# A change to a kernel

A Trainium2 kernel in Tile. Each change is traced through the code before it is run; then its result is given, and at the end why.

## The inputs

From the reference program:

~~~python
D_MODEL = 1024
BATCH = 1
SEQ = 2048
DEPTH = 1
HEAD_DIM = 64
HEADS_PER_GROUP = 8
DILATION_GROUPS = ((128, 1), (512, 4), (2048, 16))
N_GROUPS = len(DILATION_GROUPS)
ATTN_QKV_WIDTH = N_GROUPS * HEADS_PER_GROUP * HEAD_DIM
ATTN_OUT_WIDTH = HEADS_PER_GROUP * HEAD_DIM
BAND_BLOCK = 128
ROPE_THETA = 10000.0
LRU_WIDTH = 1024
LRU_BLOCKS = 16
LRU_BLOCK_WIDTH = LRU_WIDTH // LRU_BLOCKS
CONV_WIDTH = 4
LRU_C = 8.0
N_BRANCHES = 2
SPLIT_SIZES = (ATTN_QKV_WIDTH, ATTN_QKV_WIDTH, ATTN_QKV_WIDTH, ATTN_OUT_WIDTH,
               LRU_WIDTH, LRU_WIDTH, N_BRANCHES * D_MODEL)
IN_WIDTH = sum(SPLIT_SIZES)
SPLIT_POINTS = [int(v) for v in np.cumsum(SPLIT_SIZES)[:-1]]
DEEPNORM_ALPHA = (2.0 * DEPTH) ** 0.25
DEEPNORM_BETA = (8.0 * DEPTH) ** -0.25
LN_EPS = 1e-5
NEG_INF = -1e30
kernel_name = "hybrid_dilated_attn_rglru_deepnorm"
~~~

The reference program's inputs, by name, type and shape:

~~~text
x: float32 [1, 2048, 1024]
w_in: float32 [1, 1024, 9216]
b_in: float32 [1, 9216]
conv_w: float32 [1, 4, 1024]
conv_b: float32 [1, 1024]
lru_wr: float32 [1, 16, 64, 64]
lru_br: float32 [1, 1024]
lru_wi: float32 [1, 16, 64, 64]
lru_bi: float32 [1, 1024]
lru_lambda: float32 [1, 1024]
w_attn_proj: float32 [1, 512, 1024]
w_lru_proj: float32 [1, 1024, 1024]
w_out: float32 [1, 1024, 1024]
b_out: float32 [1, 1024]
ln_gain: float32 [1, 1024]
ln_bias: float32 [1, 1024]
~~~

## The kernel

This version passes the check below. Parts that the changes do not touch are left out, as marked.

~~~python
from contextlib import ExitStack
import concourse.bass as bass
import concourse.tile as tile
from concourse import mybir
from concourse.masks import make_identity
from concourse._compat import with_exitstack
F32 = mybir.dt.float32
F32R = mybir.dt.float32r
AF = mybir.ActivationFunctionType
ALU = mybir.AluOpType
PSUM = bass.MemoryType.PSUM
DRAM = bass.MemoryType.DRAM
P = 128
S = 2048
D = 1024
KT = 8
NCH = 4
CH = 512
HP = 4
NEG = 1e30
ALPHA = 2.0 ** 0.25
EPS = 1e-5
FT_Q, FT_K, FT_V = 0, 12, 24
FT_GA, FT_U, FT_GL, FT_MA, FT_MB = 36, 40, 48, 56, 64
@with_exitstack
def hybrid_block_kernel(ctx: ExitStack, tc: tile.TileContext, a: dict, out: bass.AP):
    nc = tc.nc
    sp, act, dve, pool, pe = nc.sync, nc.scalar, nc.vector, nc.gpsimd, nc.tensor
    def flat(t):
        return t.bitcast(F32)
    dram = ctx.enter_context(tc.tile_pool(name="dram", bufs=1, space=DRAM))
    ga_scr = dram.tile([4 * P, S], F32, name="ga_scr")
    o_scr = [[dram.tile([P, S], F32, name=f"o_scr{g}{hp}") for hp in range(HP)] for g in range(3)]
    st_scr = dram.tile([S, 48], F32, name="st_scr")
    at_scr = dram.tile([4 * P, S], F32, name="at_scr")
    hb_scr = dram.tile([D, S], F32, name="hb_scr")
    mg_scr = dram.tile([2 * D, S], F32, name="mg_scr")
    yb_scr = dram.tile([D, S], F32, name="yb_scr")
    v_scr = [[dram.tile([S, 256], F32, name=f"v_scr{g}{j}") for j in range(2)] for g in range(3)]
    qk_scr = {(n, u): dram.tile([P, S], F32, name=f"{n}_scr{u}") for u in range(12) for n in ("qh", "ql", "k")}
    wl_scr = [dram.tile([P, 7, CH], F32, name=f"wl_scr{p}") for p in range(36)]
    wf_scr = [dram.tile([P, 12, P], F32, name=f"wf_scr{f}") for f in range(8)]
    wo_scr = [dram.tile([P, D], F32, name=f"wo_scr{k}") for k in range(8)]
    u_scr = [dram.tile([P, CH], F32, name=f"u_scr{i}") for i in range(8)]
    cst = ctx.enter_context(tc.tile_pool(name="cst", bufs=1))
    ident = cst.tile([P, P], F32, name="ident")
    make_identity(nc, ident)
    mask = cst.tile([P, 256], F32, name="mask")
    pool.memset(mask, 0.0)
# ... lines 50 to 53 left out
    b72 = cst.tile([P, 72], F32, name="b72")
    act.dma_start(b72, a["b_in"])
    bh = cst.tile([P, 72], F32, name="bh")
    bn = cst.tile([P, 72], F32, name="bn")
    lr = cst.tile([P, 8, 8], F32, name="lr")
    act.dma_start(lr, a["lru_vec"])
    brh = cst.tile([P, 2, 8], F32, name="brh")
    sp2 = cst.tile([P, 8], F32, name="sp2")
    X = ctx.enter_context(tc.tile_pool(name="X", bufs=1))
    def big(slot, shape, dt, name):
        return (Y if slot[0] == "Y" else Z if slot[0] == "Z" else X).tile(shape, dt, name=name, tag=slot)
    now = {"n": 0}
    late, pe_late = [], []
    def later(lag, fn):
        late.append((now["n"] + lag, fn))
    def pe_later(lag, fn):
        pe_late.append((now["n"] + lag, fn))
    def run(queue):
        due = [x for x in queue if x[0] <= now["n"]]
        queue[:] = [x for x in queue if x[0] > now["n"]]
        for _, fn in due:
            fn()
    E = mybir.EngineType
    ctx.enter_context(tc.manual_schedule(engines={E.PE, E.Activation, E.DVE, E.Pool, E.SP}))
    UNIT = {1: "A11", 2: "A12", 3: "S4", 4: "A22", 5: "S1", 6: "S2", 7: "S3"}
    BLK = {1: "B11", 2: "B21", 3: "B22", 4: "T4", 5: "T1", 6: "T2", 7: "T3"}
    XSLOT = {"B11": "X2", "B21": "X3", "T2": "X4", "T3": "X5", "T1": "X1", "T4": "X0", "B12": "X0", "B22": "XA"}
    PLAIN = [(fi, k, c) for c in range(2) for fi in range(2) for k in range(2)]
    MID, EDGE, FIRST = (1, 6, 7, 5, 2, 4, 3), (1, 2, 6, 7, 4, 5, 3), (1, 2, 3, 6, 7, 5, 4)
    stA = ctx.enter_context(ExitStack())
    sl_p = stA.enter_context(tc.tile_pool(name="sl_p", bufs=1))
    ps = stA.enter_context(tc.tile_pool(name="ps", bufs=2, space=PSUM))
    NS, NL = 32, 4
    TRACE = False
    vacant = list(range(NS))
    home = {}
    def take(name, dt=F32R):
        if not vacant:
            raise RuntimeError(f"no slot at {now['n']}: {[x[1].name if hasattr(x[1],'name') else x[1] for x in home.values()]} chains {len(chains)}")
        i = vacant.pop(0)
        t = sl_p.tile([P, CH], dt, tag=f"s{i}", name=name)
        home[id(t)] = (i, t)
        return t
    def give(*ts):
        for t in ts:
            vacant.append(home.pop(id(t))[0])
    def give_sent(*ts):
        for t in ts:
            later(2, lambda t=t: give(t))
    lo_vacant = list(range(NL))
    def take_lo(name):
        i = lo_vacant.pop(0)
        return i, sl_p.tile([P, 2, CH], F32R, tag=f"lo{i}", name=name)
    half_t = cst.tile([P, 1], F32, name="half_t")
    dve.memset(half_t, 0.5)
    one_t = cst.tile([P, 1], F32, name="one_t")
    dve.memset(one_t, 1.0)
    LEN = 2.75
    chains = []
    left = {}
    class Ask:
        def __init__(self, lag=1, need=0, keep=3, cond=None, **eng):
            self.lag, self.need, self.cond, self.eng = lag, need and need + keep, cond, eng
    def spend(**eng):
        for k, v in eng.items():
            left[k] = left.get(k, 0.0) - v
    def start_chain(gen, rank=0):
        chains.append([now["n"], next(gen), gen, now["n"] + rank])
        chains.sort(key=lambda ch: ch[3])
    def run_chains():
        for ch in list(chains):
            while True:
                t, ask, gen, rank = ch
                if now["n"] < t + ask.lag or len(vacant) < ask.need:
                    break
                if ask.cond and not ask.cond():
                    break
                if any(left[e] <= 0 for e in ask.eng):
                    break
                spend(**ask.eng)
                try:
                    ch[:] = [now["n"], next(gen), gen, rank]
# ... lines 136 to 138 left out
    XB = {}
    xr = {}
    def new_block(n):
        XB[n] = big(XSLOT[n], [P, 4, 2, CH], F32R, f"x{n}") if XSLOT[n] != "XA" else \
            sl_p.tile([P, 4, 2, CH], F32R, tag="XA", name=f"x{n}")
    def hi_lo(n, kk, src, eng=dve):
        t = XB[n][:, kk]
        act.activation(t[:, 0], src, AF.Copy)
        eng.tensor_tensor(out=t[:, 1], in0=src, in1=flat(t[:, 0]), op=ALU.subtract)
    def load_raw(b, c, kk, use=""):
        kx = kk + (4 if b[1] == "2" else 0)
        r = xr[use + b, kk] = take(f"x{use}{b}{c}{kk}", F32)
        sp.dma_start(r, a["xT"][:, kx, c * CH:(c + 1) * CH])
    def drop_raw(b, kk):
        give(xr.pop((b, kk)))
    def tt(eng, out, in0, in1, op):
        eng.tensor_tensor(out=out, in0=in0, in1=in1, op=op)
    U, LO, raw = {}, {}, {}
    def load_w(s, n):
        r = raw[s, n] = take(f"w{n}_{s}", F32)
        sp.dma_start(r.rearrange("p (k f) -> p k f", f=P), w_part(s, "A21" if n[0] == "S" else n))
    def w_part(s, n):
        f = plan[s][1][int(n[1]) - 1][0]
        k = 4 * (int(n[2]) - 1)
        return a["w_in"][f, :, k:k + 4, :]
    def added(s, n, x):
        t = raw[s, n].rearrange("p (k f) -> p k f", f=P)
        pool.dma_start(t, w_part(s, x), accum_op=ALU.add)
    def sums(s):
        def add(n, x, y):
            t = raw[s, n] = take(f"{n}_{s}", F32)
            tt(pool if plan[s][0] and n == "S4" else dve, t, raw[s, x], raw[s, y], ALU.add)
        if plan[s][0]:
            add("S1", "A21", "A22")
# ... lines 173 to 179 left out
    def sum3(s):
        t = raw[s, "S3"] = raw.pop((s, "A21"))
        tt(dve, t, t, raw[s, "A11"], ALU.add)
        spend(DVE=.9)
    def prep_w(s, j):
        n = units_of(s)[j]
        r = raw.pop((s, n))
        h = take(f"h{n}_{s}")
        act.activation(h, r, AF.Copy)
# ... lines 189 to 192 left out
        if plan[s][2] is None or not plan[s][0]:
            eng = pool if j % 2 == 0 and s not in (0, 1, len(seq)) else dve
            tt(eng, l, r, flat(h), ALU.subtract)
            if eng is pool:
                spend(POOL=1.55)
            else:
                spend(DVE=.93)
        give(r)
        U[s, n] = (h, l)
        if plan[s][2] and not plan[s][0] and (j % 2 or j == 6):
            jj = j - j % 2
            t = LO[s, j // 2][1][:, 0:j - jj + 1]
            later(2, lambda: sp.dma_start(wl_scr[plan[s][3]][:, jj:j + 1], flat(t)))
    def load_lo(s, j):
        t = LO[s, j // 2] = take_lo(f"l{j}_{s}")
        n = 1 if j == 6 else 2
        sp.dma_start(flat(t[1][:, 0:n]), wl_scr[plan[s][3]][:, j:j + n])
    def units_of(s):
        return ("A11", "A12", "A21", "A22") if plan[s][2] is None else [UNIT[p] for p in plan[s][2]]
    CS = {}
    def blocks(t, g):
        return t.rearrange("p (r j) -> p j r", r=4 if g == 1 else 16)
    def qk_chain(rw, f, c):
# ... lines 216 to 247 left out
        for t, part in ((hi, "qh"), (rp, "ql")):
            dst = qk_scr[part, u]
            if g == 2:
                sp.dma_start(dst.rearrange("p (r i) -> p r i", r=16)[:, :, 32 * c:32 * c + 32],
                             flat(t).rearrange("p (r i) -> p r i", r=16))
            else:
                sp.dma_start(dst[:, c * CH:(c + 1) * CH], flat(t))
        give_sent(hi, rp)
    vs_free = [sl_p.tile([P, 4, P], F32, name=f"vs{j}") for j in range(2)]
    tog = {"n": 0}
    def v_chain(vt, sgn, f, c):
        g, hp = divmod(f - FT_V, 4)
        st = {}
        def turn():
            tp = st["tp"] = ps.tile([P, 4, P], F32, tag="t", name=f"vtp{f}_{c}", bufs=2)
            for b in range(4):
                pe.transpose(tp[:, b, :], flat(vt)[:, b * P:(b + 1) * P], ident)
            give(vt)
        yield Ask(cond=lambda: tog["n"] < 2)
        tog["n"] += 1
        pe_later(2, turn)
        yield Ask(lag=3, cond=lambda: len(vs_free) > 0, ACT=.66)
        vs = vs_free.pop(0)
        act.activation(vs, st["tp"], AF.Copy, scale=sgn)
        tog["n"] -= 1
        yield Ask()
        dst = v_scr[g][hp // 2][c * CH:(c + 1) * CH, (hp % 2) * P:(hp % 2) * P + P]
        sp.dma_start(dst.rearrange("(b p) f -> p b f", p=P), vs)
        vs_free.append(vs)
    def store_chain(t, dst):
        yield Ask()
        sp.dma_start(dst, t)
        give_sent(t)
    def mg_chain(y, sgn, f, c, bank=None):
        i = f - FT_MA
        if bank is None:
            yield Ask(lag=0, ACT=.66)
        act.activation(y, y if bank is None else bank, AF.Tanh, scale=0.5 * sgn, bias=bh[:, f:f + 1])
        if now["n"] >= base[NQ - 1]:
            act.dma_start(mg_scr[i * P:(i + 1) * P, c * CH:(c + 1) * CH], y)
            give(y)
            return
        if base[len(seq) - 2] + 3 <= now["n"] < base[len(seq) + 2]:
            act.dma_start(mg_scr[i * P:(i + 1) * P, c * CH:(c + 1) * CH], y)
            yield Ask()
            give_sent(y)
            return
        yield Ask()
        sp.dma_start(mg_scr[i * P:(i + 1) * P, c * CH:(c + 1) * CH], y)
        give_sent(y)
    def silu_chain(y, sgn, f, c):
        yield Ask(lag=0, ACT=1.32, need=1)
        t = take(f"si{f}_{c}", F32)
        act.activation(t, y, AF.Tanh, scale=0.5 * sgn, bias=bh[:, f:f + 1])
        act.activation(y, y, AF.Identity, scale=0.5 * sgn, bias=bh[:, f:f + 1])
        yield Ask(DVE=.75)
        dve.scalar_tensor_tensor(out=y, in0=t, scalar=1.0, in1=y, op0=ALU.add, op1=ALU.mult)
        give(t)
        cs = slice(c * CH, (c + 1) * CH)
        if f < FT_U:
            i = f - FT_GA
            yield Ask()
            sp.dma_start(ga_scr[i * P:(i + 1) * P, cs], y)
            give_sent(y)
        else:
            i = f - FT_GL
            if c != 1 or i not in put_off:
                GLG[i, c] = y
                return
            yield Ask()
            sp.dma_start(hb_scr[i * P:(i + 1) * P, cs], y)
            give_sent(y)
    lrn = cst.tile([P, 4, 8], F32, name="lrn")
    ubs = sl_p.tile([P, 8, 5, 5], F32, name="ubs")
    hst = sl_p.tile([P, 8, 2], F32, name="hst")
    ub_free = [sl_p.tile([P, CH + 4], F32, name=f"ub{j}") for j in range(3)]
    GLG, GW = {}, {}
    begun, gated, done = ({i: 0 for i in range(8)} for _ in range(3))
    gate = {"busy": False, "live": 0}
    put_off = (0, 2, 4, 6)
    def lru(i, c, ub):
        nm = f"{i}_{c}"
        f = FT_U + i
        if c == 1 and i in put_off:
            yield Ask(lag=0, need=1, keep=1, cond=lambda: len(ub_free) > 1)
            ub = ub_free.pop(0)
            sp.dma_start(ub[:, 3:3 + CH], u_scr[i])
        bring_gw = c in ((0, 1) if i in put_off else (0, 2))
        if bring_gw:
            yield Ask(lag=0, need=1, keep=1)
            gr = take("gr" + nm, F32)
            sp.dma_start(gr[:, 0:P], a["wr"][i])
            sp.dma_start(gr[:, P:2 * P], a["wi"][i])
        if c == 1 and i in put_off:
            yield Ask(lag=4)
        yield Ask(lag=0, need=1, keep=6, cond=lambda: gate["live"] < 2 and begun[i] == c, ACT=1.3, DVE=2.7)
        gate["live"] += 1
        begun[i] += 1
        v = take("v" + nm, F32)
        act.activation(ub[:, 0:3], ubs[:, i, c, 0:3], AF.Copy)
        act.activation(v, ub[:, 0:CH], AF.Identity, scale=lrn[:, 0, i:i + 1], bias=lr[:, 4, i:i + 1])
        for j in range(1, 4):
            dve.scalar_tensor_tensor(out=v, in0=ub[:, j:j + CH], scalar=lrn[:, j, i:i + 1], in1=v,
                                     op0=ALU.mult, op1=ALU.add)
        act.activation(ubs[:, i, c + 1, 0:3], ub[:, CH:CH + 3], AF.Copy)
        ub_free.append(ub)
        if bring_gw:
            yield Ask(ACT=.4, DVE=.4, lag=2, need=1, keep=1)
            w = GW[i] = take("gw" + nm)
            act.activation(w[:, 0:2 * P], gr[:, 0:2 * P], AF.Copy)
            tt(dve, w[:, 2 * P:], gr[:, 0:2 * P], flat(w[:, 0:2 * P]), ALU.subtract)
            give(gr)
        yield Ask(lag=0, cond=lambda: gated[i] == c)
        gw = GW[i].rearrange("p (l j f) -> p l j f", l=2, j=2)
        yield Ask(need=2, keep=1, ACT=.66, DVE=.75)
        vh, vl = take("vh" + nm), take("vl" + nm)
        act.activation(vh, v, AF.Copy)
        tt(dve, vl, v, flat(vh), ALU.subtract)
        yield Ask(lag=2, cond=lambda: not gate["busy"])
        gate["busy"] = True
        pg = []
        def gates():
            for j in range(2):
                g = ps.tile([P, CH], F32, tag="g", name=f"g{j}{nm}", bufs=2)
                pe.matmul(g, gw[:, 0, j], vh, start=True, stop=False)
                pe.matmul(g, gw[:, 0, j], vl, start=False, stop=False)
                pe.matmul(g, gw[:, 1, j], vh, start=False, stop=True)
                pg.append(g)
            give(vh, vl)
            if c in ((0, 3) if i in put_off else (1, 3)):
                give(GW[i])
# ... lines 379 to 403 left out
        h = take("h" + nm, F32)
        dve.tensor_tensor_scan(out=h, data0=tr, data1=s, initial=hst[:, i, 0:1], op0=ALU.mult, op1=ALU.add)
        dve.tensor_copy(hst[:, i, 0:1], h[:, CH - 1:CH])
        done[i] = c + 1
        gate["live"] -= 1
        give(tr, s)
        if c == 1 and i in put_off:
            yield Ask(lag=0, need=1, keep=3)
            g = GLG[i, 1] = take("glg" + nm, F32)
            sp.dma_start(g, hb_scr[i * P:(i + 1) * P, CH:2 * CH])
            yield Ask(lag=2)
        yield Ask(POOL=1.4, cond=lambda: (i, c) in GLG)
        g = GLG.pop((i, c))
        tt(pool, g, g, h, ALU.mult)
        give(h)
# ... lines 419 to 427 left out
    for i in range(8):
        seq += [ug[i], light.pop(0), qk[i], light.pop(0)] if i % 2 else [qk[8 + i // 2], ug[i], light.pop(0), qk[i]]
    seq += light
    plan = []
    for h in range(2):
        for p, (kind, f0, f1) in enumerate(seq):
            plan.append((h, ((f0, kind), (f1, kind)), None if p == 0 else EDGE if p == len(seq) - 1 else FIRST if p == 1 else MID, p, kind))
    NQ = len(plan)
    ticks = [8 if pl[2] is None else 7 for pl in plan]
    base = [sum(ticks[:s]) for s in range(NQ + 1)]
    def total(dst, bank, u, f, sgn, bias):
        if bias:
            b = (b72 if sgn > 0 else bn)[:, f:f + 1]
            dve.scalar_tensor_tensor(out=dst, in0=bank, scalar=b, in1=u, op0=ALU.add, op1=ALU.add)
        else:
            tt(dve, dst, bank, u, ALU.add)
    def result(s, fi, c, bank, u):
        kind = plan[s][4]
# ... lines 446 to 465 left out
        else:
            i = f - FT_U
            if c == 1 and i in put_off:
                y = take("y" + nm, F32)
                total(y, bank, u, f, sgn, True)
                act.activation(ubs[:, i, 2, 0:3], y[:, CH - 3:CH], AF.Copy)
                start_chain(store_chain(y, u_scr[i]))
                return
            ub = ub_free.pop(0)
            total(ub[:, 3:3 + CH], bank, u, f, sgn, True)
            start_chain(lru(i, c, ub), 7 if c % 2 else 0)
    def product(s, j):
        order = plan[s][2]
        if order is None:
            fi, k, c = PLAIN[j]
            n, x, first, last, end = f"A{fi + 1}{k + 1}", XB[f"B{k + 1}{c + 1}"], k == 0, k == 1, c == 1
        else:
            n, x, first, last, end = UNIT[order[j]], XB[BLK[order[j]]], True, True, True
        if first:
            Q["b"] = ps.tile([P, CH], F32, tag="q", name=f"q{j}_{s}", bufs=4)
        bank = Q["b"]
        h, l = U[s, n]
        i = 0
        for kk in range(4):
            ks = slice(kk * P, (kk + 1) * P)
            for w, xx in ((h, 0), (h, 1), (l, 0)):
                pe.matmul(bank, w[:, ks], x[:, kk, xx], start=(first and i == 0), stop=(last and i == 11))
                i += 1
            if i == 6:
                run(pe_late)
        if end:
# ... lines 497 to 499 left out
            if u % 2 or u == 6:
                lo_vacant.append(LO.pop((s, u // 2))[0])
    def evacuate(s, j):
        half, _, order, _, _ = plan[s]
# ... lines 504 to 536 left out
        for n, p in last.items():
            if n in Q and pid in p and all(order.index(x) <= j for x in p):
                give(Q.pop(n))
    Q = {}
    COST = {1: dict(ACT=.66), 2: dict(DVE=.72), 6: dict(DVE=.72), 7: dict(DVE=.72), 5: dict(DVE=1.45), 4: dict(DVE=.72), 3: dict(DVE=.72)}
    events = {}
    def at(t, fn):
        events.setdefault(t, []).append(fn)
    for s in range(1, NQ):
# ... lines 546 to 563 left out
        for j in range(7):
            if plan[s][0] and j % 2 == 0:
                at(t0 + j - 1, lambda s=s, j=j: load_lo(s, j))
            at(t0 + j, lambda s=s, j=j: prep_w(s, j))
    for s, pl in enumerate(plan):
        if pl[0] and pl[4] == "ug":
            i = pl[1][1][0] - FT_U
            if i not in put_off:
                continue
            at(base[s] - 12, lambda i=i: start_chain(lru(i, 1, None)))
    def keep_raw(b, c, kk):
        load_raw(b, c, kk, "c")
    def one_block(b, kk):
        if kk == 0:
            new_block(b)
        hi_lo(b, kk, xr["c" + b, kk])
        spend(ACT=.66, DVE=.72)
    def comb(kk):
        r11, r12, r22 = (xr["c" + b, kk] for b in ("B11", "B12", "B22"))
        tt(dve, r11, r11, r12, ALU.subtract)
        tt(dve, r12, r22, r12, ALU.subtract)
        tt(dve, r22, r11, r22, ALU.add)
        spend(DVE=2.1)
    def comb4(kk):
        tt(dve, xr["cB21", kk], xr["cB22", kk], xr["cB21", kk], ALU.subtract)
        drop_raw("cB22", kk)
        spend(DVE=.7)
    def comb_part(n, kk):
        b = {"T1": "cB11", "T2": "cB22", "T3": "cB12", "T4": "cB21"}[n]
        if kk == 0:
            new_block(n)
        hi_lo(n, kk, xr[b, kk])
        if n != "T2":
            drop_raw(b, kk)
        spend(ACT=.66, DVE=.72)
    K4 = range(4)
    def bring(t, b, c):
        at(t - 3, lambda: [keep_raw(b, c, kk) for kk in K4])
        at(t, lambda: [one_block(b, kk) for kk in K4])
    E0 = base[len(seq)] - 7
    for t, b, c in ((2, "B11", 2), (3, "B21", 2), (6, "B12", 3), (7, "B22", 3)):
        bring(E0 + t, b, c)
    for kk in K4:
        at(E0 + 8 + kk, lambda kk=kk: comb(kk))
# ... lines 608 to 614 left out
    def drop_cs():
        for t in CS[0] + CS[1]:
            give(t)
    def load_cs(half):
        for k in range(2):
            c = 2 * half + k
            CS[k] = (take(f"cos{c}", F32), take(f"sin{c}", F32))
            sp.dma_start(CS[k][0], a["cos"][:, c * CH:(c + 1) * CH])
            sp.dma_start(CS[k][1], a["sin"][:, c * CH:(c + 1) * CH])
# ... lines 624 to 626 left out
    HALF = (slice(0, 64), slice(64, P))
    USLOT = (("X3", "X2"), ("X0", "X4"), ("Y0", "X1"))
    VSLOT = {(0, 0): "X5", (2, 0): "Y1", (1, 0): "Y2", (0, 1): "X5", (2, 1): "Y1", (1, 1): "Y2"}
    units = {}
    def unit(u):
        return (0, 2, 1)[u % 3], u // 3
    def unit_parts(u):
# ... lines 634 to 637 left out
        def k_part(j):
            cols = slice(j * S // 2, (j + 1) * S // 2)
            def split(t):
                K = units[u][1]
                if u == 0:
                    act.activation(K[:, 0, t], flat(K[:, 1, t]), AF.Copy)
                    eng = dve
                else:
                    pool.tensor_copy(K[:, 0, t], flat(K[:, 1, t]))
                    eng = pool
                eng.tensor_tensor(out=K[:, 1, t], in0=flat(K[:, 1, t]), in1=flat(K[:, 0, t]), op=ALU.subtract)
            def fn():
                if j == 0:
                    units[u][1] = big(ks, [P, 2, S], F32R, f"B{u}")
                sp.dma_start(flat(units[u][1][:, 1, cols]), q["k"][:, cols])
                for i in range(2):
                    c0 = (2 * j + i) * CH
                    later(3 + i if u < 2 else 1, lambda c0=c0: split(slice(c0, c0 + CH)))
            return fn
        def q_part(i, n):
            def fn():
                if i == 0:
                    units[u][0] = big(qs, [P, 2, S], F32R, f"A{u}")
                sp.dma_start(flat(units[u][0][:, i]), q[n])
            return fn
        return [k_part(0), k_part(1), q_part(0, "qh"), q_part(1, "ql")]
    VT = {}
    def v_parts(g, j):
        src = v_scr[g][j]
        def part(i):
            def fn():
                if i == 0:
                    VT[g, j] = big(VSLOT[g, j], [P, 16, 256], F32, f"V{g}{j}")
                V = VT[g, j]
                if g == 0:
                    sp.dma_start(V[:, 4 * i:4 * i + 4], src[i * CH:(i + 1) * CH].rearrange("(n p) f -> p n f", p=P))
                elif g == 1:
                    sp.dma_start(V[:, 4 * i:4 * i + 4], src[i * CH:(i + 1) * CH].rearrange("(j r) f -> j r f", r=4))
                else:
                    sp.dma_start(V[:, 4 * i:4 * i + 4], src.rearrange("(i r) f -> i r f", r=16)[:, 4 * i:4 * i + 4])
            return fn
        return [part(i) for i in range(4)]
    def scales():
        lam = lr[:, 7, :]
        yield Ask(lag=1, DVE=.4)
        t = [cst.tile([P, 8], F32, name=f"spt{i}") for i in range(4)]
# ... lines 684 to 701 left out
    def consts():
        dve.tensor_scalar(out=bh, in0=b72, scalar1=0.5, scalar2=None, op0=ALU.mult)
        dve.tensor_scalar(out=bn, in0=b72, scalar1=-1.0, scalar2=None, op0=ALU.mult)
        dve.tensor_scalar(out=brh, in0=lr[:, 5:7, :], scalar1=0.5, scalar2=None, op0=ALU.mult)
        dve.tensor_scalar(out=lrn, in0=lr[:, 0:4, :], scalar1=-1.0, scalar2=None, op0=ALU.mult)
        dve.memset(ubs, 0.0)
        dve.memset(hst, 0.0)
    sp2n = cst.tile([P, 8], F32, name="sp2n")
    left.update(PE=0.0, ACT=0.0, DVE=0.0, POOL=0.0)
# ... lines 711 to 745 left out
    at(10, lambda: start_chain(scales()))
    first, second, third, firstv = unit_parts(0), unit_parts(1), unit_parts(2), v_parts(0, 0)
    low = NS
    where = [(s, j) for s in range(NQ) for j in range(ticks[s])]
    for T, (s, j) in enumerate(where):
        now["n"] = T
        for k in ("PE", "ACT", "DVE", "POOL"):
# ... lines 753 to 755 left out
        product(s, j)
        for fn in events.pop(T, []):
            fn()
        run(late)
        run_chains()
        if s == NQ - 1:
            for fn in ((), first[:2], first[2:], second[:2], firstv, second[2:], ())[j]:
                fn()
        evacuate(s, j)
# ... lines 765 to 781 left out
    at_p = stB.enter_context(tc.tile_pool(name="at_p", bufs=2, reuse_waits="tile"))
    Y = stB.enter_context(tc.tile_pool(name="Y", bufs=1, reuse_waits="tile"))
    aps = stB.enter_context(tc.tile_pool(name="aps", bufs=2, space=PSUM, reuse_waits="tile"))
    def prev(g, n):
        if g == 0:
            return n - 1 if n >= 1 else None
        if g == 1:
            return n - 4 if n >= 4 else None
        return None
    st = {}
    sta, ot = {}, {}
    def first(i, j):
        u, q = divmod(i, 4)
        g, _ = unit(u)
        return 0 if prev(g, 4 * q + j) is not None else P
    def scores(i):
        u, q = divmod(i, 4)
        g, _ = unit(u)
        A, B = units[u]
        if q == 0:
            sta[u] = at_p.tile([P, 16, 4], F32, tag="sta", name=f"sta{u}", bufs=3)
            ot[u] = at_p.tile([P, S], F32, tag="ot", name=f"ot{u}")
        for w in range(2):
            s = st["s", i, w] = [aps.tile([P, 2, 256], F32, tag="s", name=f"s{i}{w}{h}", bufs=4) for h in range(2)]
            for j in range(2):
                n = 4 * q + 2 * w + j
                lo = first(i, 2 * w + j)
                for x, y in ((0, 0), (1, 0), (0, 1)):
                    for h, hs in enumerate(HALF):
                        K = B[hs, y]
                        if g == 2:
                            k = K.rearrange("p (c r j) -> p r c j", c=4, r=16)[:, n]
                        elif lo:
                            k = K[:, n * P:(n + 1) * P]
                        elif g == 0:
                            k = K[:, (n - 1) * P:(n + 1) * P]
                        else:
                            c, r = divmod(n, 4)
                            k = K[:, (c - 1) * CH:(c + 1) * CH].rearrange("p (c r j) -> p r c j", c=2, r=4)[:, r]
                        pe.matmul(s[h][:, j, lo:256], A[hs, x, n * P:(n + 1) * P], k, start=(x + y == 0), stop=(y == 1))
    def peak(i, j, h):
        u, q = divmod(i, 4)
        lo = first(i, j)
        if h == 0:
            st["p", i, j] = at_p.tile([P, 2, 256], F32, tag="p", name=f"p{i}{j}", bufs=8)
        dve.tensor_tensor_reduce(out=st["p", i, j][:, h, lo:256], in0=st["s", i, j // 2][h][:, j % 2, lo:256],
                                 in1=mask[:, lo:256], scale=1.0, scalar=3e38, op0=ALU.add, op1=ALU.min,
                                 accum_out=sta[u][:, 4 * q + j, h:h + 1])
    def expo(i, j, h):
        u, q = divmod(i, 4)
        p = st["p", i, j][:, h, first(i, j):256]
        s = sta[u][:, 4 * q + j]
        act.activation(p, p, AF.Exp, scale=-1.0, bias=s[:, h:h + 1], accum_out=s[:, 2 + h:3 + h])
    def turn(i, j):
        p = st.pop(("p", i, j))
        pt = st["t", i, j] = aps.tile([P, 4, P], F32, tag="t", name=f"pt{i}{j}", bufs=3)
        for h in range(2):
            for x in range(first(i, j) // P, 2):
                pe.transpose(pt[:, 2 * h + x, :], p[:, h, x * P:(x + 1) * P], ident)
    def bring(i, j, eng):
        dst, src = at_p.tile([P, 4, P], F32, tag="pt", name=f"ptb{i}{j}", bufs=5), st["t", i, j]
        st["t", i, j] = dst
        if first(i, j):
            dst, src = (t.rearrange("p (h x) f -> p h x f", x=2)[:, :, 1, :] for t in (dst, src))
        if eng is act:
            act.activation(dst, src, AF.Copy)
        else:
            dve.tensor_copy(dst, src)
    def values(i):
        u, q = divmod(i, 4)
        g, hp = unit(u)
        V = VT[g, hp // 2]
        o = st["o", i] = aps.tile([P, 4, P], F32, tag="o", name=f"o{i}", bufs=1)
        for j in range(4):
            ptb = st.pop(("t", i, j))
            n = 4 * q + j
            for x in range(first(i, j) // P, 2):
                for h, hs in enumerate(HALF):
                    v0 = P * (hp % 2) + 64 * h
                    pe.matmul(o[hs, j, :], V[:, n if x else prev(g, n), v0:v0 + 64], ptb[:, 2 * h + x, :],
                              start=(x == first(i, j) // P), stop=(x == 1))
    def leave(i):
        u, q = divmod(i, 4)
        g, hp = unit(u)
        o, t = st.pop(("o", i)), ot[u]
        cs = slice(q * CH, (q + 1) * CH)
        if g == 0:
            dve.tensor_copy(t[:, cs].rearrange("p (b q) -> p b q", b=4), o)
        elif g == 1:
            dve.tensor_copy(t[:, cs].rearrange("p (j r) -> p j r", r=4), o.rearrange("p r j -> p j r"))
        else:
            dve.tensor_copy(t.rearrange("p (j r) -> p j r", r=16)[:, :, 4 * q:4 * q + 4], o.rearrange("p r j -> p j r"))
        if g < 2:
            later(1, lambda: sp.dma_start(o_scr[g][hp][:, cs], t[:, cs]))
        elif q == 3:
            later(1, lambda: sp.dma_start(o_scr[g][hp], t))
        if q == 3:
            f0 = 4 * (3 * hp + g)
            dst = st_scr[:, f0:f0 + 4]
            if g == 0:
                later(1, lambda: sp.dma_start(dst.rearrange("(n q) f -> q n f", q=P), sta[u]))
            elif g == 2:
                later(1, lambda: sp.dma_start(dst.rearrange("(q n) f -> q n f", q=P), sta[u]))
            else:
                for c in range(4):
                    later(1, lambda c=c: sp.dma_start(dst[c * CH:(c + 1) * CH].rearrange("(q r) f -> q r f", r=4),
                                                      sta[u][:, 4 * c:4 * c + 4]))
    WL, WA, WO, HH, AT = {}, {}, {}, {}, {}
    def split(h, l, scale=None, eng=dve):
        r = flat(l)
        if scale is None:
            act.activation(h, r, AF.Copy)
            eng.tensor_tensor(out=l, in0=r, in1=flat(h), op=ALU.subtract)
        else:
            act.activation(h, r, AF.Copy, scale=scale)
            dve.scalar_tensor_tensor(out=l, in0=r, scalar=scale, in1=flat(h), op0=ALU.mult, op1=ALU.subtract)
    def prep_wl(f, lag):
        if f % 2 == 0:
            WL["t"] = big(("X2", "X5", "X0", "X1")[f // 2], [P, 2, 2, 8, P], F32R, f"wl{f}")
        t = WL[f] = WL["t"][:, f % 2]
        for j in range(2):
            ks = slice(4 * j, 4 * j + 4)
            sp.dma_start(flat(t[:, 1, ks]), wf_scr[f][:, 4 + 4 * j:8 + 4 * j])
            later(lag, lambda ks=ks: split(t[:, 0, ks], t[:, 1, ks], 0.5))
    def load_h(c, k, lag):
        if k % 4 == 0:
            HH["t"] = big((("X3", "X4"), ("Z0", "Z1"))[c % 2][k // 4], [P, 4, 2, CH], F32R, f"h{c}{k}")
        t = HH[c, k] = HH["t"][:, k % 4]
        sp.dma_start(flat(t[:, 1]), hb_scr[k * P:(k + 1) * P, c * CH:(c + 1) * CH])
        def parts():
            if c:
                split(t[:, 0], t[:, 1])
            else:
                pool.tensor_copy(t[:, 0], flat(t[:, 1]))
                pool.tensor_tensor(out=t[:, 1], in0=flat(t[:, 1]), in1=flat(t[:, 0]), op=ALU.subtract)
        later(lag, parts)
    NG = 48
    for fn in v_parts(2, 0) + third:
        fn()
    VORD = {1: (1, 0), 16: (0, 1), 20: (2, 1), 24: (1, 1)}
    loads = []
    for i in range(NG + 2):
        u = i // 4
        on, off = i < NG, 0 < i <= NG
        run(late)
        if i in VORD:
            loads += v_parts(*VORD[i])
        if i % 4 == 0 and 1 <= u <= 9:
            loads += unit_parts(u + 2)
        for _ in range(2):
            if loads:
                loads.pop(0)()
        if on:
            scores(i)
        if i > 1:
            leave(i - 2)
        if off:
            expo(i - 1, 3, 0)
            expo(i - 1, 3, 1)
        if on:
            peak(i, 0, 0)
            peak(i, 0, 1)
            expo(i, 0, 0)
            peak(i, 1, 0)
        if off:
            turn(i - 1, 0)
            bring(i - 1, 0, act)
            turn(i - 1, 1)
            bring(i - 1, 1, dve)
        if on:
            expo(i, 0, 1)
            peak(i, 1, 1)
            peak(i, 2, 0)
        if off:
            turn(i - 1, 2)
            bring(i - 1, 2, act)
        if on:
            expo(i, 1, 0)
        if off:
            turn(i - 1, 3)
            bring(i - 1, 3, act if i % 2 and u % 3 != 1 else dve)
            values(i - 1)
        if on:
            peak(i, 2, 1)
            peak(i, 3, 0)
            peak(i, 3, 1)
            expo(i, 1, 1)
            expo(i, 2, 0)
            expo(i, 2, 1)
        if i in (41, 42):
            prep_wl(i - 41, 4)
        if 44 <= i < 48:
            load_h(0, 2 * (i - 44), 1)
            load_h(0, 2 * (i - 44) + 1, 1)
        if i in (46, 47):
            prep_wl(i - 44, 4)
        now["n"] += 1
    now["n"] += 9
    run(late)
    for f in range(4, 8):
        prep_wl(f, f - 3)
    stB.close()
    Z = ctx.enter_context(tc.tile_pool(name="Z", bufs=1, reuse_waits="tile"))
    rc_p = ctx.enter_context(tc.tile_pool(name="rc_p", bufs=4, reuse_waits="tile"))
    fp = ctx.enter_context(tc.tile_pool(name="fp", bufs=2, space=PSUM, reuse_waits="tile"))
    stC = ctx.enter_context(ExitStack())
    cb_p = stC.enter_context(tc.tile_pool(name="cb_p", bufs=2, reuse_waits="tile"))
    wt_p = stC.enter_context(tc.tile_pool(name="wt_p", bufs=1, reuse_waits="tile"))
    def gt(name):
        return rc_p.tile([P, CH], F32, tag="gt", name=name)
    W = {}
    def load_stats():
        W["s"] = wt_p.tile([P, 16, 48], F32, name="stats")
        sp.dma_start(W["s"], st_scr.rearrange("(b p) f -> p b f", p=P))
        sel = W["sel"] = wt_p.tile([P, 12, 2, 64], F32R, name="sel")
        pool.memset(flat(sel), 1.0)
        for sgn in (1, -1):
            pool.affine_select(out=sel, in_=flat(sel), pattern=[[-4 * sgn, 12], [-2 * sgn, 2], [0, 64]],
                               compare_op=ALU.is_ge, fill=0.0, base=0 if sgn > 0 else 1, channel_multiplier=sgn)
    def weigh():
        v = W["s"].rearrange("p b (k g f) -> p (b k) g f", g=3, f=4)
        w = wt_p.tile([P, 64, 3, 2], F32, name="wgt")
        M = wt_p.tile([P, 64, 2], F32, name="wmx")
        hl = W["hl"] = wt_p.tile([P, 928], F32R, name="whl")
        m = [v[:, :, g, 0:2] for g in range(3)]
        dve.memset(flat(hl[:, 768:]), 0.0)
        dve.tensor_tensor(out=M, in0=m[0], in1=m[1], op=ALU.min)
        dve.tensor_tensor(out=M, in0=M, in1=m[2], op=ALU.min)
        for g in range(3):
            dve.tensor_tensor(out=w[:, :, g], in0=M, in1=m[g], op=ALU.subtract)
        act.activation(w, w, AF.Exp)
        def norm():
            for g in range(3):
                dve.tensor_tensor(out=v[:, :, g, 0:2], in0=w[:, :, g], in1=v[:, :, g, 2:4], op=ALU.mult)
            dve.tensor_tensor(out=M, in0=m[0], in1=m[1], op=ALU.add)
            dve.tensor_tensor(out=M, in0=M, in1=m[2], op=ALU.add)
            dve.reciprocal(out=M, in_=M)
            for g in range(3):
                dve.tensor_tensor(out=w[:, :, g], in0=w[:, :, g], in1=M, op=ALU.mult)
            p = hl[:, 0:768].rearrange("p (k g h e) -> p k g h e", g=3, h=2, e=2)
            act.activation(p[..., 0], w, AF.Copy)
            dve.tensor_tensor(out=p[..., 1], in0=w, in1=flat(p[..., 0]), op=ALU.subtract)
        later(1, norm)
    def spread(c):
        tp = fp.tile([P, 4, P], F32, tag="ct", name=f"wtp{c}", bufs=1)
        for b in range(4):
            k = 48 * (4 * c + b)
            pe.transpose(tp[:, b, :], flat(W["hl"][:, k:k + P]), ident)
        wt = W[c] = wt_p.tile([P, CH], F32R, tag="wT", name=f"wT{c}", bufs=2)
        act.activation(wt.rearrange("p (b q) -> p b q", b=4), tp, AF.Copy)
    def combine(c, hp):
        cs = slice(c * CH, (c + 1) * CH)
        nm = f"{c}{hp}"
        oc = cb_p.tile([P, 4, CH], F32, tag="oc", name="oc" + nm)
# ... lines 1036 to 1038 left out
        def mix():
            for g in range(3):
                bc = fp.tile([P, CH], F32, tag="z", name=f"bc{nm}{g}", bufs=3)
                pe.matmul(bc, W["sel"][:, 3 * hp + g].rearrange("p h d -> p (h d)"), W[c], start=True, stop=True)
                dve.tensor_tensor(out=oc[:, g], in0=oc[:, g], in1=bc, op=ALU.mult)
            for g in (1, 2):
                pool.tensor_tensor(out=oc[:, 0], in0=oc[:, 0], in1=oc[:, g], op=ALU.add)
            pool.tensor_tensor(out=oc[:, 3], in0=oc[:, 0], in1=oc[:, 3], op=ALU.mult)
            later(1, lambda: sp.dma_start(at_scr[hp * P:(hp + 1) * P, cs], oc[:, 3]))
        pe_later(1, mix)
    def prep_wa(f, lag):
        if f % 4 == 0:
            WA["t"] = big(("X3", "X4")[f // 4], [P, 4, 2, 4, P], F32R, f"wa{f}")
        t = WA[f] = WA["t"][:, f % 4]
        sp.dma_start(flat(t[:, 1]), wf_scr[f][:, 0:4])
        later(lag, lambda: split(t[:, 0], t[:, 1], 0.5))
    def load_wo(k):
        if k % 2 == 0:
            WO["t"] = big(("Z2", "X5", "X0", "X1")[k // 2], [P, 2, 2, D], F32R, f"wo{k}")
        WO[k] = WO["t"][:, k % 2]
        for j in range(2):
            cs = slice(j * CH, (j + 1) * CH)
            sp.dma_start(flat(WO[k][:, 1, cs]), wo_scr[k][:, cs])
    def split_wo(k, j):
        cs = slice(j * CH, (j + 1) * CH)
        split(WO[k][:, 0, cs], WO[k][:, 1, cs])
    def load_at(c, k, lag):
        if k == 0:
            AT[c] = big("X2", [P, 4, 2, CH], F32R, f"at{c}")
        t = AT[c]
        sp.dma_start(flat(t[:, k, 1]), at_scr[k * P:(k + 1) * P, c * CH:(c + 1) * CH])
        later(lag, lambda: split(t[:, k, 0], t[:, k, 1]))
    cmb = {4 + (3 * i) // 2: divmod(i, 4) for i in range(16)}
    wo = [(k, j) for k in range(4) for j in range(2)] + [(4, 0), (5, 0), (4, 1), (5, 1), (6, 0), (7, 0), (6, 1), (7, 1)]
    GB = {}
    def load_gb(n):
        c, f = divmod(n, 8)
        GB[n] = gt(f"gB{n}")
        sp.dma_start(GB[n], mg_scr[D + f * P:D + (f + 1) * P, c * CH:(c + 1) * CH])
    def yb_job(n):
# ... lines 1079 to 1083 left out
        yb = fp.tile([P, CH], F32, tag="y", name=f"yb{c}{f}", bufs=4)
        for k in range(8):
            xx = HH[c, k]
            pe.matmul(yb, WL[f][:, 0, k], xx[:, 0], start=(k == 0), stop=False)
            pe.matmul(yb, WL[f][:, 0, k], xx[:, 1], start=False, stop=False)
            pe.matmul(yb, WL[f][:, 1, k], xx[:, 0], start=False, stop=(k == 7))
            if k == 3:
                run(pe_late)
        gb = GB.pop(n)
        dve.scalar_tensor_tensor(out=gb, in0=gb, scalar=1.0, in1=yb, op0=ALU.add, op1=ALU.mult)
        later(1, lambda: sp.dma_start(yb_scr[f * P:(f + 1) * P, cs], gb))
        now["n"] += 1
    YG = {}
    def load_ya(i):
        c, f = divmod(i, 8)
        cs = slice(c * CH, (c + 1) * CH)
        YG[i] = gt(f"gA{i}"), rc_p.tile([P, CH], F32, tag="rc", name=f"ybr{i}")
        sp.dma_start(YG[i][0], mg_scr[f * P:(f + 1) * P, cs])
        sp.dma_start(YG[i][1], yb_scr[f * P:(f + 1) * P, cs])
    load_gb(0)
    load_gb(1)
    for n in range(32):
# ... lines 1106 to 1117 left out
        for k in range(1 if 16 <= n < 20 else 2 if n >= 30 else 0):
            later(0, lambda q=wo.pop(0): split_wo(*q))
        yb_job(n)
        if n >= 30:
# ... lines 1122 to 1139 left out
    vx_p = ctx.enter_context(tc.tile_pool(name="vx_p", bufs=1, reuse_waits="tile"))
    vec = []
    def load_vec(j):
        vec.append(vx_p.tile([P, D], F32, name=f"vec{j}"))
        sp.dma_start(vec[j], a["vecs"][j:j + 1, :].broadcast_to([P, D]))
    epst = cst.tile([P, 1], F32, name="epst")
    dve.memset(epst, EPS)
    ME, XR, MS = {}, {}, {}
    def ya_job(i):
        c, f = divmod(i, 8)
        if i + 3 < 32:
            load_ya(i + 3)
        ga, yb = YG.pop(i)
        ya = fp.tile([P, CH], F32, tag="y", name=f"ya{c}{f}", bufs=4)
        for k in range(4):
            xx = AT[c][:, k]
            pe.matmul(ya, WA[f][:, 0, k], xx[:, 0], start=(k == 0), stop=False)
            pe.matmul(ya, WA[f][:, 0, k], xx[:, 1], start=False, stop=False)
            pe.matmul(ya, WA[f][:, 1, k], xx[:, 0], start=False, stop=(k == 3))
        if f == 0:
            ME[c] = big(("Z0", "Z1")[c % 2], [P, 8, CH], F32, f"me{c}")
        dve.scalar_tensor_tensor(out=ga, in0=ga, scalar=1.0, in1=ya, op0=ALU.add, op1=ALU.mult)
        pool.tensor_tensor(out=ME[c][:, f], in0=ga, in1=yb, op=ALU.add)
    def load_xr(tt):
        XR[tt] = vx_p.tile([P, D], F32, tag="x", name=f"x{tt}", bufs=3)
        sp.dma_start(XR[tt], a["x"][tt * P:(tt + 1) * P, :])
    def split_m(tt, ks=slice(0, 8)):
        c, b = divmod(tt, 4)
        m = ME[c][:, ks, b * P:(b + 1) * P]
        if ks.start == 0:
            MS[tt] = tuple(vx_p.tile([P, 8, P], F32R, tag=t, name=f"{t}{tt}", bufs=2) for t in ("mh", "ml"))
        mh, ml = (t[:, ks] for t in MS[tt])
        act.activation(mh, m, AF.Copy)
        dve.tensor_tensor(out=ml, in0=m, in1=flat(mh), op=ALU.subtract)
    def out_job(tt):
        rows = slice(tt * P, (tt + 1) * P)
        x = XR.pop(tt)
        dve.scalar_tensor_tensor(out=x, in0=x, scalar=ALPHA, in1=vec[0], op0=ALU.mult, op1=ALU.add)
        mh, ml = MS.pop(tt)
        last = tt == 15
        parts = [slice(0, CH), slice(CH, CH + 256), slice(CH + 256, D)] if last else [slice(0, CH), slice(CH, D)]
        zz = [fp.tile([P, CH], F32, tag="z", name=f"z{tt}{n}", bufs=3)[:, 0:hs.stop - hs.start] for n, hs in enumerate(parts)]
        for k0, k1 in ((0, 6), (6, 8)) if tt == 0 else ((0, 8),) if tt % 4 else ((0, 7), (7, 8)):
            for z, hs in zip(zz, parts):
                for k in range(k0, k1):
                    w = WO[k]
                    pe.matmul(z, mh[:, k], w[:, 0, hs], start=(k == 0), stop=False)
                    pe.matmul(z, mh[:, k], w[:, 1, hs], start=False, stop=False)
                    pe.matmul(z, ml[:, k], w[:, 0, hs], start=False, stop=(k == 7))
        if tt + 1 < 16:
            load_xr(tt + 1)
            split_m(tt + 1, slice(0, 8 if (tt + 1) % 4 else 7))
        st_ = cst.tile([P, 4, 6], F32, tag="st", name=f"st{tt}", bufs=2)
        n = 0
        for z, hs in zip(zz, parts):
            dve.tensor_tensor(out=x[:, hs], in0=x[:, hs], in1=z, op=ALU.add)
            step = 256 if last else CH
            for q in range(hs.start, hs.stop, step):
                dve.bn_stats(out=st_[:, n, :], in_=x[:, q:q + step])
                n += 1
        mv = cst.tile([P, 4], F32, tag="mv", name=f"mv{tt}", bufs=2)
        dve.bn_aggr(out=mv[:, 0:2], in_=st_[:, 0:n])
        act.activation(mv[:, 2:3], mv[:, 1:2], AF.Sqrt, bias=epst)
        halves = (slice(0, CH), slice(CH, D))
        def centre(hs):
            dve.scalar_tensor_tensor(out=x[:, hs], in0=x[:, hs], scalar=mv[:, 0:1], in1=vec[1][:, hs],
                                     op0=ALU.subtract, op1=ALU.mult)
        centre(halves[0])
# ... lines 1208 to 1211 left out
        dve.tensor_tensor(out=mv[:, 2:3], in0=mv[:, 2:3], in1=mv[:, 3:4], op=ALU.mult)
        for hs, eng in zip(halves, (sp, act) if last else (act, act)):
            if hs.start:
                centre(hs)
            dve.scalar_tensor_tensor(out=x[:, hs], in0=x[:, hs], scalar=mv[:, 2:3], in1=vec[2][:, hs],
                                     op0=ALU.mult, op1=ALU.add)
            eng.dma_start(out[rows, hs], x[:, hs])
    for i in range(8):
        run(late)
        ya_job(i)
        split_wo(*wo.pop(0))
        if i in (3, 5, 7):
            load_vec((i - 3) // 2)
# ... lines 1225 to 1232 left out
    def bring_at(c):
        if c < NCH:
            for k in range(4):
                load_at(c, k, 1)
# ... lines 1237 to 1257 left out
    def ft(v):
        return v.reshape(8, P).T
    def blockdiag(w):
        z = np.zeros((8, P, P), w.dtype)
        for g in range(16):
            f, e = divmod(g, 2)
            z[f, 64 * e:64 * e + 64, 64 * e:64 * e + 64] = w[g]
        return z
# ... lines 1266 to 1282 left out
def kernel(**inputs):
# ... lines 1284 to 1288 left out
    lay = _layout(inputs)
    arrays, aps = {}, {}
    for name, v in lay.items():
        arrays[f"in_{name}_dram"] = v
        aps[name] = nc.dram_tensor(f"in_{name}_dram", v.shape, _mybir.dt.from_np(v.dtype), kind="ExternalInput").ap()
    out = nc.dram_tensor("out_0_dram", (S, D), _mybir.dt.float32, kind="ExternalOutput").ap()
    with _tile.TileContext(nc) as tc:
        hybrid_block_kernel(tc, aps, out)
    r = _run(nc, [arrays], core_ids=[0])
    return r.results[0]["out_0_dram"].reshape(1, S, D)
~~~

## The check

Each version is built for the chip and then run in the instruction-level simulator with its race detector on. The run must end, and the outputs must be finite and agree with the reference within bounds. A version can fail by a data race, a semaphore race, a deadlock, NaN or inf, wrong values, a read of memory that it has not written, or a refusal by the build. The simulator fills memory that was never written with NaN and refuses most reads of bytes that still belong to an earlier tile. Tile gives a tile its slot at its first write; tiles of one tag take their slots in the order in which the code first writes them, while other ready work may be reordered; a deadlock over slots is found when the kernel is built.

## Change 1, to the kernel above

~~~diff
--- before.py
+++ after.py
@@ -319,7 +319,7 @@
             give_sent(y)
     lrn = cst.tile([P, 4, 8], F32, name="lrn")
     ubs = sl_p.tile([P, 8, 5, 5], F32, name="ubs")
-    hst = sl_p.tile([P, 8, 2], F32, name="hst")
+    hst = sl_p.tile([P, 8, 4], F32, name="hst")
     ub_free = [sl_p.tile([P, CH + 4], F32, name=f"ub{j}") for j in range(3)]
     GLG, GW = {}, {}
     begun, gated, done = ({i: 0 for i in range(8)} for _ in range(3))
@@ -832,17 +832,25 @@
         p = st["p", i, j][:, h, first(i, j):256]
         s = sta[u][:, 4 * q + j]
         act.activation(p, p, AF.Exp, scale=-1.0, bias=s[:, h:h + 1], accum_out=s[:, 2 + h:3 + h])
-    def turn(i, j):
-        p = st.pop(("p", i, j))
-        pt = st["t", i, j] = aps.tile([P, 4, P], F32, tag="t", name=f"pt{i}{j}", bufs=3)
-        for h in range(2):
+    def turn(i, w):
+        js = (2 * w, 2 * w + 1)
+        pp = [st.pop(("p", i, j)) for j in js]
+        t = st["t", i, w] = [aps.tile([P, 2, 2, 2, 64], F32, tag="t", name=f"pt{i}{w}{k}", bufs=4) for k in range(2)]
+        for j in js:
             for x in range(first(i, j) // P, 2):
-                pe.transpose(pt[:, 2 * h + x, :], p[:, h, x * P:(x + 1) * P], ident)
-    def bring(i, j, eng):
-        dst, src = at_p.tile([P, 4, P], F32, tag="pt", name=f"ptb{i}{j}", bufs=5), st["t", i, j]
-        st["t", i, j] = dst
-        if first(i, j):
-            dst, src = (t.rearrange("p (h x) f -> p h x f", x=2)[:, :, 1, :] for t in (dst, src))
+                for h in range(2):
+                    for k, r in enumerate(HALF):
+                        pe.transpose(t[k][:, j % 2, x, h, :], pp[j % 2][r, h, x * P:(x + 1) * P], ident[r, r])
+    def bring(i, w, k, eng):
+        if k == 0:
+            st["p", i, w] = at_p.tile([P, 2, 2, 2, P], F32, tag="pt", name=f"ptb{i}{w}", bufs=3)
+        src = st["t", i, w][k]
+        dst = st["p", i, w][..., HALF[k]]
+        lo = [first(i, 2 * w + j) // P for j in range(2)]
+        if lo[1]:
+            dst, src = (t[:, :, 1] for t in (dst, src))
+        else:
+            dst, src = (t.rearrange("p j x h q -> p (j x) h q")[:, lo[0]:] for t in (dst, src))
         if eng is act:
             act.activation(dst, src, AF.Copy)
         else:
@@ -851,14 +859,14 @@
         u, q = divmod(i, 4)
         g, hp = unit(u)
         V = VT[g, hp // 2]
-        o = st["o", i] = aps.tile([P, 4, P], F32, tag="o", name=f"o{i}", bufs=1)
+        o = st["o", i] = aps.tile([P, 4, P], F32, tag="t", name=f"o{i}", bufs=4)
         for j in range(4):
-            ptb = st.pop(("t", i, j))
+            ptb = st["p", i, j // 2]
             n = 4 * q + j
             for x in range(first(i, j) // P, 2):
                 for h, hs in enumerate(HALF):
                     v0 = P * (hp % 2) + 64 * h
-                    pe.matmul(o[hs, j, :], V[:, n if x else prev(g, n), v0:v0 + 64], ptb[:, 2 * h + x, :],
+                    pe.matmul(o[hs, j, :], V[:, n if x else prev(g, n), v0:v0 + 64], ptb[:, j % 2, x, h, :],
                               start=(x == first(i, j) // P), stop=(x == 1))
     def leave(i):
         u, q = divmod(i, 4)
@@ -939,33 +947,28 @@
             expo(i - 1, 3, 0)
             expo(i - 1, 3, 1)
         if on:
-            peak(i, 0, 0)
-            peak(i, 0, 1)
-            expo(i, 0, 0)
+            for h in range(2):
+                peak(i, 0, h)
+                expo(i, 0, h)
             peak(i, 1, 0)
+            peak(i, 1, 1)
         if off:
             turn(i - 1, 0)
-            bring(i - 1, 0, act)
-            turn(i - 1, 1)
-            bring(i - 1, 1, dve)
-        if on:
-            expo(i, 0, 1)
-            peak(i, 1, 1)
-            peak(i, 2, 0)
-        if off:
-            turn(i - 1, 2)
-            bring(i - 1, 2, act)
+            bring(i - 1, 0, 0, act)
+            bring(i - 1, 0, 1, dve)
         if on:
             expo(i, 1, 0)
+            expo(i, 1, 1)
+            peak(i, 2, 0)
+            peak(i, 2, 1)
         if off:
-            turn(i - 1, 3)
-            bring(i - 1, 3, act if i % 2 and u % 3 != 1 else dve)
+            turn(i - 1, 1)
+            bring(i - 1, 1, 0, act)
+            bring(i - 1, 1, 1, dve)
             values(i - 1)
         if on:
-            peak(i, 2, 1)
             peak(i, 3, 0)
             peak(i, 3, 1)
-            expo(i, 1, 1)
             expo(i, 2, 0)
             expo(i, 2, 1)
         if i in (41, 42):
~~~

### Trace

1. The hunks, in order.
- `hst` grows from [P, 8, 2] to [P, 8, 4] fp32 in `sl_p`.
- `turn(i, w)` handles two blocks at once. It pops `("p", i, 2w)` and `("p", i, 2w+1)`, takes two PSUM tiles [P, 2, 2, 2, 64] of tag "t" with bufs 4 (was 3), and transposes 64-partition halves with `ident[r, r]`.
- `bring(i, w, k, eng)` takes an SBUF tile [P, 2, 2, 2, P] of tag "pt" with bufs 3 (was [P, 4, P], bufs 5) and stores it under `st["p", i, w]` (was `st["t", i, j]`).
- `values` moves `o` from tag "o" (bufs 1) to tag "t" (bufs 4) and reads `st["p", i, j // 2]` without a pop.
- The loop body is reordered around two `turn` and four `bring` calls.

2. `hst`. The growth is 8 × 2 × 4 = 64 bytes per partition. `dve.memset(hst, 0.0)` covers the whole tile, and the printed uses are `hst[:, i, 0:1]`. Part of `lru` is left out. The slot size may round up; the stage total cannot be formed from the printed lines.

3. PSUM banks in `aps`. The Trainium skill, "PSUM — Partial Sum Buffer", gives 8 banks of 2 KiB per partition. Before: "s" 4, "t" 3, "o" 1, total 8. After: "s" 4, "t" 4, total 8. A new "t" tile is 2·2·2·64·4 = 2048 bytes, and `o` is 4·128·4 = 2048 bytes. Each fills one bank exactly, so the pool fits.

4. SBUF in `at_p`. Tag "pt" was 5 × 2048 = 10240 bytes; it is now 3 × 4096 = 12288 bytes, 2048 more per partition. The pools that stay live at lines 765 to 781 are not printed, so no total is formed. A refusal for space remains possible but is not shown.

5. Does the key `st["p", i, w]` collide with the score tiles `st["p", i, j]` that `peak` stores? Group m = i − 1 is traced in iteration i.
- `peak(m, j, 0)` stored keys j = 0..3 in iteration m.
- `expo(m, 3, h)` reads key 3 at the top of iteration i. Keys 0, 1, 2 were last read by `expo` in iteration m.
- `turn(m, 0)` pops keys 0 and 1. `bring(m, 0, 0)` then stores key 0 anew.
- `turn(m, 1)` pops keys 2 and 3, both still score tiles. `bring(m, 1, 0)` stores key 1, vacant since the first pop.
- `values(m)` reads keys `j // 2` = 0, 0, 1, 1: the two transposed tiles.
The `peak(i, ...)` calls between them use index i, not m. The reuse of the key is clean.

6. Is every `peak` and `expo` still issued, in order? Peaks: (0,0), (0,1), (1,0), (1,1), (2,0), (2,1), (3,0), (3,1). Expos: (0,0), (0,1), (1,0), (1,1), (2,0), (2,1) in iteration i, and (3,0), (3,1) in iteration i + 1. Each expo follows its peak, and each `turn` follows the expos of its two blocks. All eight of each are present.

7. The transposes. Input `pp[j % 2][r, h, x*P:(x+1)*P]` is 64 query partitions by 128 keys, starting at partition 0 or 64. `ident[r, r]` is 64 × 64 and starts at the same partition, which is the match that the Trainium skill, "TensorE: Matmul & The Clock Gate", asks of both SBUF operands of a row tile. The output `t[k][:, j % 2, x, h, :]` is 128 keys by 64 queries, fp32, 256 bytes at an aligned offset. The shapes agree.

8. Do two row tiles write one bank? The PSUM page warns that different row tiles writing one bank at once collide. In `for k, r in enumerate(HALF)`, half 0 writes only `t[0]` and half 1 only `t[1]`, two live tiles in two banks. The transposes never accumulate, and each region is written once, so cleared written-bits cost nothing.

9. Does `bring` read unwritten PSUM? `turn` writes x from `first(i, j) // P` to 1.
- g = 0, q = 0, w = 0: n = 0 has no predecessor, n = 1 has: lo = [1, 0]. The else branch takes `(j x)[1:]` = (0,1), (1,0), (1,1), exactly what was written.
- g = 0 elsewhere: lo = [0, 0], all four.
- g = 1, q = 0, and all of g = 2: lo = [1, 1], slice `[:, :, 1]`, only x = 1.
- g = 1, q ≥ 1: lo = [0, 0].
The case [0, 1] needs n with a predecessor and n + 1 without; `prev` never gives it. In `dst`, j steps 512 and x steps 256 elements, so `(j x)` merges even after the slice `[..., HALF[k]]`. At most three free dims remain.

10. Does `values` read what `bring` wrote? It reads `ptb[:, j % 2, x, h, :]` for the same x range, 128 query columns; k = 0 wrote columns 0..63 and k = 1 columns 64..127. Column q holds query q, as the old full transpose gave. ACT reads `t[0]` and DVE reads `t[1]`, different banks, and their SBUF writes are disjoint.

11. Slots of tag "t", five tiles per iteration over four slots. In iteration i the writes are a0, a1 (`turn` 0), b0, b1 (`turn` 1), o.
- At a0, `o(i-2)` has its reader `leave(i - 2)` issued earlier in this iteration on DVE, ahead of the peaks. It depends on `values(i-2)` from iteration i − 1.
- Iteration 1: a0, a1, b0, b1 take four free slots; `o(0)` needs a fifth and waits for a0, whose reader `bring(0, 0, 0, act)` was issued before.
- Iteration 2: the order continues a0', a1', b0', b1', o(1). The tile four places before each is a1, b0, b1, o(0), a0'. Their readers are three brings of iteration 1, `leave(0)` at the top of iteration 2, and `bring(1, 0, 0)`. All precede the new write in program order.
- Iteration 48 turns group 47; `leave(46)` runs there and `leave(47)` at i = 49.
No write waits on a later instruction, so no cycle forms under the manual schedule.

12. Does `o` in a reused bank accumulate correctly? Each region `o[hs, j, :]` begins with `start=True`. The halves h lie in different quadrants, and group j ends at x = 1 before j + 1 starts. Stale bits from transposes are cleared by that first matmul. A previous half-height transpose into the same bank is separated by its ACT or DVE read, on which the slot release depends.

13. Tags "pt" and "p". "pt": two tiles per group, three slots; the w = 0 tile of group m reuses a slot whose reader is `values(m-2)` or `values(m-1)`, issued in an earlier iteration, and w = 1 likewise. "p", eight slots: `peak(i, 0)` and `peak(i, 1)` come while group i − 1 holds four, six in all; their slots belong to group i − 2, turned in iteration i − 1. Tag "s": `scores(i)` waits on peaks of i − 1, all issued in the prior iteration.

14. Weighing. No fault follows from the printed lines. The possible ones, by order of meeting, are a build refusal (2 KiB more SBUF, or the half-height transpose form) and then a bank conflict between row tiles. The riskiest new access is the pair of 64-row transposes, closed by `t[k]` giving each half its own tile. The forecast is a pass.

Verdict before the run: it passes the check (chance of passing: 80 in 100).

### Result

The version passed the check. It also gave the right result on a Trainium2 chip.

## Why change 1 passed

A near version failed with a data race:

~~~text
PsumBankConflict: PSUM bank conflict (core 0): PE WRITE(pt000_14459) and the earlier PE WRITE(pt000_14459) both use PSUM bank 4, partitions 0-31, and nothing orders them: the earlier instruction is PE instruction #6505 and engine PE is only synchronized with PE instructions through #6480. PSUM collision: two Tensor Engine matmuls from different row tiles (stationary operands at SBUF partitions 0 and 64, tiling mode 64x128) write the same PSUM bank quadrant (partitions 0-127 and 0-127) without ordering. The PE array runs different row tiles of one tiling mode concurrently; on trn2 this is NRT error 1004 (PSUM_COLLISION) at 4 or more fp32 columns per matmul and silently wrong sums at 1-2 colum [cut]
~~~

From that version to this one (the hunks that bear on the fault; one other is left out):

~~~diff
--- before.py
+++ after.py
@@ -836,20 +836,20 @@
         js = (2 * w, 2 * w + 1)
         pp = [st.pop(("p", i, j)) for j in js]
-        t = st["t", i, w] = [aps.tile([P, 2, 2, P], F32, tag="t", name=f"pt{i}{w}{h}", bufs=4) for h in range(2)]
+        t = st["t", i, w] = [aps.tile([P, 2, 2, 2, 64], F32, tag="t", name=f"pt{i}{w}{k}", bufs=4) for k in range(2)]
         for j in js:
             for x in range(first(i, j) // P, 2):
-                for k in range(2):
-                    for h in range(2):
-                        r = HALF[(h + k) % 2]
-                        pe.transpose(t[h][:, j % 2, x, r], pp[j % 2][r, h, x * P:(x + 1) * P], ident[r, r])
-    def bring(i, w, h, eng):
-        src = st["t", i, w][h]
-        dst = at_p.tile([P, 2, 2, P], F32, tag="pt", name=f"ptb{i}{w}{h}", bufs=6)
-        st["t", i, w][h] = dst
+                for h in range(2):
+                    for k, r in enumerate(HALF):
+                        pe.transpose(t[k][:, j % 2, x, h, :], pp[j % 2][r, h, x * P:(x + 1) * P], ident[r, r])
+    def bring(i, w, k, eng):
+        if k == 0:
+            st["p", i, w] = at_p.tile([P, 2, 2, 2, P], F32, tag="pt", name=f"ptb{i}{w}", bufs=3)
+        src = st["t", i, w][k]
+        dst = st["p", i, w][..., HALF[k]]
         lo = [first(i, 2 * w + j) // P for j in range(2)]
         if lo[1]:
-            dst, src = (t[:, :, 1, :] for t in (dst, src))
+            dst, src = (t[:, :, 1] for t in (dst, src))
         else:
-            dst, src = (t.rearrange("p j x q -> p (j x) q")[:, lo[0]:, :] for t in (dst, src))
+            dst, src = (t.rearrange("p j x h q -> p (j x) h q")[:, lo[0]:] for t in (dst, src))
         if eng is act:
             act.activation(dst, src, AF.Copy)
~~~

The weakest place is the new half-height transposes in `turn`. `pp[j % 2][r, h, x * P:(x + 1) * P]` and `ident[r, r]` start at partition 0 or 64, so they run as two different row tiles. The rule, from the Trainium skill, "PSUM — Partial Sum Buffer", and repeated by the message: different row tiles must not write one bank at once, and software has to keep them apart. The message adds that the array runs them concurrently, so program order on PE does not do it.

The passing version indexes the PSUM tile by the half: `for k, r in enumerate(HALF)` with output `t[k][:, j % 2, x, h, :]`. Tile 0 receives only partition-0 operands, tile 1 only partition-64 operands. Each tile is 2·2·2·64·4 = 2048 bytes, one whole bank.

The near version indexed by head: `t[h]` with `r = HALF[(h + k) % 2]`. For h = 0, k = 0 gave partition 0 and k = 1 gave partition 64, both into `t[0]`. That is the pair in the message: two PE writes to `pt000_14459`, bank 4, operands at partitions 0 and 64, mode 64x128. Disjoint columns `r` do not help. The change to `bring`, with `[..., HALF[k]]`, rejoins the halves in SBUF. The original kernel was safe because it transposed all 128 partitions with the whole `ident`.

The trace in hindsight. Step 8 decided the case: it tied each row half to its own tile `t[k]`, the very point on which the near version failed. The result settles the doubts of steps 2 and 4 (the extra 64 and 2048 bytes per partition fit), the acceptance of the 64-row transpose form in step 7, the `(j x)` merge in step 9, and the five-over-four slot rotation of step 11. Steps 2 and 4 rested on left-out lines and said so. Step 11 assumed that slots rotate in order.

To carry over. When a change splits a matmul or transpose into operands that start at different SBUF partitions (row tiles of one tiling mode), check which index picks the PSUM tile: unless the writes are ordered or go to different bank quadrants, it must be the row half, since separate columns of one bank do not keep two row tiles apart.
